# Tensor-engine filler matmuls and a per-tile split of the third column group at the layer boundary

A Trainium2 kernel in raw Bass, reviewed for correctness before it was run.

## The reference

~~~python
import math
import jax, jax.numpy as jnp
from jax import lax
import numpy as np
D_MODEL = 2048
BATCH = 1
SEQ = 256
DEPTH = 2
EXPAND = 2
W_MIX = EXPAND * D_MODEL
W_CONV = W_MIX // 2
CONV_GROUPS = 16
CONV_WIDTH = 3
N_RET_HEADS = 8
W_RET = W_MIX - W_CONV
RET_DV = W_RET // N_RET_HEADS
RET_DK = RET_DV // 2
W_QK = N_RET_HEADS * RET_DK
RET_CHUNK = 128
ROPE_THETA = 10000.0
NORM_EPS = 1e-6
W_IN_SPLITS = (W_CONV, W_CONV, W_CONV, W_CONV, W_QK, W_QK, W_RET, W_RET)
W_IN_TOTAL = sum(W_IN_SPLITS)
kernel_name = "hybrid_shortconv_retention_parallel_heads"
def _rmsnorm(x, gain):
    xf = x.astype(jnp.float32)
    y = xf * lax.rsqrt(jnp.mean(xf * xf, axis=-1, keepdims=True) + NORM_EPS)
    return (y * gain.astype(jnp.float32)).astype(x.dtype)
def _rope(t, positions):
    half = t.shape[-1] // 2
    inv_freq = ROPE_THETA ** (-jnp.arange(half, dtype=jnp.float32) / half)
    ang = positions.astype(jnp.float32)[..., None] * inv_freq
    cos, sin = jnp.cos(ang)[:, :, None, :], jnp.sin(ang)[:, :, None, :]
    tf = t.astype(jnp.float32)
    t1, t2 = tf[..., :half], tf[..., half:]
    return jnp.concatenate([t1 * cos - t2 * sin, t1 * sin + t2 * cos], axis=-1)
def _causal_short_conv(u, w):
    s = u.shape[1]
    up = jnp.pad(u, ((0, 0), (CONV_WIDTH - 1, 0), (0, 0)))
    return sum(w[k] * up[:, k:k + s] for k in range(CONV_WIDTH))
def _retention_chunkwise(q, k, v):
    b, s, h, dk = q.shape
    dv = v.shape[-1]
    n = s // RET_CHUNK
    log_gamma = jnp.log(1.0 - 2.0 ** (-5.0 - jnp.arange(h, dtype=jnp.float32)))
    idx = jnp.arange(RET_CHUNK, dtype=jnp.float32)
    diff = idx[:, None] - idx[None, :]
    decay_in = jnp.where(diff[None] >= 0,
                         jnp.exp(jnp.maximum(diff, 0.0)[None] * log_gamma[:, None, None]), 0.0)
    zeta = jnp.exp((RET_CHUNK - 1 - idx)[:, None] * log_gamma[None])
    xi = jnp.exp((idx + 1.0)[:, None] * log_gamma[None])
    gamma_chunk = jnp.exp(RET_CHUNK * log_gamma)
    qc = q.reshape(b, n, RET_CHUNK, h, dk)
    kc = k.reshape(b, n, RET_CHUNK, h, dk)
    vc = v.reshape(b, n, RET_CHUNK, h, dv)
    scores = jnp.einsum('bnihd,bnjhd->bnhij', qc, kc) * decay_in[None, None]
    inner = jnp.einsum('bnhij,bnjhe->bnihe', scores, vc)
    kv = jnp.einsum('bnjhd,bnjhe->bnhde', kc * zeta[None, None, :, :, None], vc)
    def step(state, kv_i):
        return gamma_chunk[None, :, None, None] * state + kv_i, state
    _, states_prev = lax.scan(step, jnp.zeros((b, h, dk, dv), jnp.float32), jnp.moveaxis(kv, 1, 0))
    states_prev = jnp.moveaxis(states_prev, 0, 1)
    cross = jnp.einsum('bnihd,bnhde->bnihe', qc, states_prev) * xi[None, None, :, :, None]
    return (inner + cross).reshape(b, s, h, dv)
def _head_groupnorm(y, gain):
    mu = jnp.mean(y, axis=-1, keepdims=True)
    var = jnp.mean(jnp.square(y - mu), axis=-1, keepdims=True)
    yn = (y - mu) * lax.rsqrt(var + NORM_EPS)
    return yn.reshape(y.shape[0], y.shape[1], -1) * gain.astype(jnp.float32)
def _mixer_layer(x, c, positions, norm_pre, norm_post, w_ada, b_ada, w_in, conv_w, gn_gain, w_out):
    b, s, _ = x.shape
    mod = jax.nn.silu(c) @ w_ada + b_ada
    shift, scale, gate = jnp.split(mod, 3, axis=-1)
    h = _rmsnorm(x, norm_pre) * (1.0 + scale[:, None, :]) + shift[:, None, :]
    z = h @ w_in
    offs = list(np.cumsum(W_IN_SPLITS)[:-1])
    gb, gcin, u, g_c, q, k, v, g_r = jnp.split(z, offs, axis=-1)
    y_conv = gb * _causal_short_conv(gcin * u, conv_w)
    y_conv = y_conv * jax.nn.silu(g_c)
    q = _rope(q.reshape(b, s, N_RET_HEADS, RET_DK), positions)
    k = _rope(k.reshape(b, s, N_RET_HEADS, RET_DK), positions) * (RET_DK ** -0.5)
    v = v.reshape(b, s, N_RET_HEADS, RET_DV).astype(jnp.float32)
    ret = _head_groupnorm(_retention_chunkwise(q, k, v), gn_gain).astype(x.dtype)
    y_ret = ret * jax.nn.silu(g_r)
    o = jnp.concatenate([y_conv, y_ret], axis=-1) @ w_out
    return x + gate[:, None, :] * _rmsnorm(o, norm_post)
def setup_inputs(seed: int = 0) -> dict:
    key = jax.random.key(seed)
    ks = jax.random.split(key, 12)
    f32 = jnp.float32
    x = jax.random.normal(ks[0], (BATCH, SEQ, D_MODEL), f32)
    c = jax.random.normal(ks[1], (BATCH, D_MODEL), f32)
    offset = jax.random.randint(ks[2], (BATCH, 1), 0, 1024, dtype=jnp.int32)
    positions = jnp.arange(SEQ, dtype=jnp.int32)[None, :] + offset
    norm_pre = 1.0 + 0.05 * jax.random.normal(ks[3], (DEPTH, D_MODEL), f32)
    norm_post = 1.0 + 0.05 * jax.random.normal(ks[4], (DEPTH, D_MODEL), f32)
    w_ada = 0.1 * D_MODEL ** -0.5 * jax.random.normal(ks[5], (DEPTH, D_MODEL, 3 * D_MODEL), f32)
    b_ada = 0.01 * jax.random.normal(ks[6], (DEPTH, 3 * D_MODEL), f32)
    w_in = D_MODEL ** -0.5 * jax.random.normal(ks[7], (DEPTH, D_MODEL, W_IN_TOTAL), f32)
    conv_w = CONV_WIDTH ** -0.5 * jax.random.normal(ks[8], (DEPTH, CONV_WIDTH, W_CONV), f32)
    gn_gain = 1.0 + 0.05 * jax.random.normal(ks[9], (DEPTH, W_RET), f32)
    w_out = W_MIX ** -0.5 * jax.random.normal(ks[10], (DEPTH, W_MIX, D_MODEL), f32)
    return {"x": x, "c": c, "positions": positions, "norm_pre": norm_pre, "norm_post": norm_post,
            "w_ada": w_ada, "b_ada": b_ada, "w_in": w_in, "conv_w": conv_w,
            "gn_gain": gn_gain, "w_out": w_out}
def reference(x, c, positions, norm_pre, norm_post, w_ada, b_ada, w_in, conv_w, gn_gain, w_out):
    for l in range(DEPTH):
        x = _mixer_layer(x, c, positions, norm_pre[l], norm_post[l], w_ada[l], b_ada[l],
                         w_in[l], conv_w[l], gn_gain[l], w_out[l])
    return x
_drawn_inputs = setup_inputs
def setup_inputs(seed=0):
    import zlib
    import numpy as np
    out = dict(_drawn_inputs(seed))
    spreads = {}
    factors = {'norm_pre': 6.423, 'norm_post': 8.0, 'b_ada': 3.971, 'gn_gain': 200.0}
    for name, (base, spread) in spreads.items():
        noise = np.random.default_rng([zlib.crc32(name.encode()), seed]).standard_normal(out[name].shape)
        drawn = base * np.exp(spread * noise) if base else spread * noise
        out[name] = __import__('jax').numpy.asarray(drawn.astype(out[name].dtype))
    for name, factor in factors.items():
        out[name] = (out[name] * factor).astype(out[name].dtype)
    return out
~~~

## The kernel before

This version passed the check below.

Parts that the change does not touch are left out, as marked.

~~~python
import math
from collections import namedtuple
from contextlib import ExitStack
from itertools import chain
import numpy as np
import concourse.bass as bass
from concourse import mybir
F32 = mybir.dt.float32
F32R = mybir.dt.float32r
I32 = mybir.dt.int32
ALU = mybir.AluOpType
ACT = mybir.ActivationFunctionType
P = 128
D = 2048
S = 256
LAYERS = 2
KT = D // P
NT = S // P
W_CONV = 2048
HEADS = 8
DK, DV = 128, 256
HALF = DK // 2
W_QK = HEADS * DK
CONV_K = 3
EPS = 1e-6
COL_GB, COL_GC, COL_U, COL_G = 0, W_CONV, 2 * W_CONV, 3 * W_CONV
COL_Q = 4 * W_CONV
COL_V = COL_Q + 2 * W_QK
COL_GR = COL_V + HEADS * DV
BLK = 512
TILES = BLK // P
CK = 4
GROUPS = KT // CK
TURNS = 4
NB = D // BLK
OUT_CH = 2 * D // (CK * P)
SLOTS = 4
RING = 4
COL = 32
QK, VV, GR, GC, UU, GG, GB = range(7)
BLOCKS = 7
BLOCK_COL = {VV: COL_V, GR: COL_GR, GC: COL_GC, UU: COL_U, GG: COL_G, GB: COL_GB}
OUT_ORDER = (0, 1, 2, 4, 5, 6, 7, 3)
PRM_B, PRM_PRE, PRM_GN, PRM_C, PRM_CW = 0, 96, 128, 160, 176
PRM = 272
Chunk = namedtuple("Chunk", "out l j b g q first last")
def chunk_table():
    table, q = [], 0
    for g in range(GROUPS):
        for b in range(BLOCKS):
            table.append(Chunk(False, 0, 0, b, g, q, True, True))
            q += 1
    for l in range(LAYERS):
        for j in range(1 if l == 0 else 0, TURNS):
            for b in range(BLOCKS):
                for g in range(GROUPS):
                    table.append(Chunk(False, l, j, b, g, q, g == 0, g == GROUPS - 1))
                q += 1
        for nb in range(NB):
            for w in range(OUT_CH):
                table.append(Chunk(True, l, nb, 0, w, q, w == 0, w == OUT_CH - 1))
            q += 1
    return table
CH = chunk_table()
AT_IN = {(c.l, c.j, c.b, c.g): n for n, c in enumerate(CH) if not c.out}
AT_OUT = {(c.l, c.j, c.g): n for n, c in enumerate(CH) if c.out}
FRONT = GROUPS * BLOCKS
NEXT = AT_IN[1, 0, 0, 0]
BY_TILES = [(AT_OUT[l, NB - 1, OUT_CH - 2], AT_OUT[l, NB - 1, OUT_CH - 1]) for l in range(LAYERS)] + [(NEXT, NEXT + 1)]
IN_RING = [(n, h) for n in range(len(CH)) if n != NEXT for h in range(2)]
RING_NO = {nh: u for u, nh in enumerate(IN_RING)}
UNITS = [(0, g, half, None) for g in range(GROUPS) for half in range(2)]
UNITS += [(1, g, None, i) for i in range(NT) for g in range(2)]
UNITS += [(1, g, half, None) for g in range(2, GROUPS) for half in range(2)]
UNIT = {u: k for k, u in enumerate(UNITS)}
COLUMNS = [(0, g, None) for g in range(GROUPS)] + [(1, g, i) for i in range(NT) for g in range(2)]
COLUMNS += [(1, g, None) for g in range(2, GROUPS)]
COLUMN = {u: k for k, u in enumerate(COLUMNS)}
FRONT_AFTER = [2, 2, 2, 2, 1, 1, 1] + [2, 1, 1, 1, 1, 1, 1] + [2, 1, 1, 1, 0, 0, 0] + [0] * BLOCKS
Steps_at = namedtuple("Steps_at", "rope radd trq qkt v scores p inner stats sgr yn mult tr yrhi yrlo"
                      " gcopy cu trc y0 conv sg gate trg ymul yhi ylo")
USUAL = Steps_at(rope=5, radd=6, trq=6, qkt=8, v=9, scores=7, p=9, inner=9, stats=11, sgr=13, yn=13, mult=14,
                 tr=14, yrhi=16, yrlo=17, gcopy=17, cu=21, trc=21, y0=23, conv=24, sg=25, gate=29, trg=29,
                 ymul=31, yhi=32, ylo=33)
FIRST = Steps_at(rope=2, radd=3, trq=4, qkt=6, v=3, scores=6, p=8, inner=9, stats=11, sgr=7, yn=13, mult=13,
                 tr=17, yrhi=19, yrlo=20, gcopy=99, cu=8, trc=9, y0=11, conv=12, sg=9, gate=10, trg=21,
                 ymul=23, yhi=24, ylo=25)
ALL_TURNS = LAYERS * TURNS
def base(t):
    return AT_IN[0, 0, 0, GROUPS - 1] if t == 0 else AT_IN[t // TURNS, t % TURNS, 0, 0]
def steps(t):
    return FIRST if t == 0 else USUAL
ADA = [(part, g) for g in range(GROUPS) for part in (1, 0)]
ADA_CHUNKS = [[base(t) + s for s in at] for t, at in (
    (1, (11, 13, 15, 17)), (1, (20, 22, 23, 25)), (2, (0, 1, 2, 4)), (2, (7, 8, 10, 12)),
    (2, (15, 16, 18, 19)), (2, (22, 23, 25, 26)), (3, (2, 4, 7, 8)), (3, (12, 13, 15, 16)))]
ADA_SUM = [base(t) + s for t, s in ((1, 18), (1, 26), (2, 5), (2, 12), (2, 20), (2, 27), (3, 10), (3, 18))]
GATE_CHUNKS, GATE_SUM, GATE_AT = (0, 2, 4, 5), 6, 7
def front_at(n, i):
    g, at = divmod(2 * GROUPS + sum(FRONT_AFTER[:n]) + i, 2 * GROUPS)
    return g, at
def on_vector(k, kc):
    return k >= 2 and kc % 2 == 1
def front_done(k, kc):
    if k < 2:
        return GROUPS * k + kc + 1
    return (0 if on_vector(k, kc) else 2 * GROUPS) + GROUPS // 2 * (k - 2) + kc // 2 + 1
def load_table():
    table = []
    def front(g, part, kc):
        table.append(("front", 2 * g + (1 - part), kc))
    for part in (1, 0):
        for kc in range(GROUPS):
            front(0, part, kc)
    for n, c in enumerate(CH):
        for m, at in enumerate(ADA_CHUNKS):
            if n in at:
                table.append(("ada", m, at.index(n)))
        if c.out and c.g in GATE_CHUNKS:
            table.append(("gate", NB * c.l + c.j, GATE_CHUNKS.index(c.g)))
        table.append(("w", n, 0))
        if n < FRONT:
            for i in range(FRONT_AFTER[n]):
                g, at = front_at(n, i)
                front(g, 1 - at // GROUPS, at % GROUPS)
    return table
LOADS = load_table()
PLACE = {what: i for i, what in enumerate(LOADS)}
def stage_values():
    at, out = [0] * SLOTS, []
    for i, (kind, n, _) in enumerate(LOADS):
        at[i % SLOTS] += 32 if kind == "w" and not CH[n].out and CH[n].b == QK else 16
        out.append(at[i % SLOTS])
    return out
STAGED = stage_values()
def build(nc, x, c, positions, norm_pre, norm_post, w_ada, b_ada, w_in, conv_w, gn_gain, w_out,
          consts, decay, out):
    ctx = ExitStack()
    with ctx:
        top = [-(-nc.sbuf_base // 64) * 64]
        def place(name, shape, dt=F32, at=None):
            offset = top[0] if at is None else at
            t = nc.alloc_sbuf_tensor_at(name, shape, dt, offset=offset)
            if at is None:
                size = 4
                for n in shape[1:]:
                    size *= n
                top[0] += -(-size // 32) * 32
            return t, offset
        def sb(name, shape, dt=F32):
            return place(name, shape, dt)[0]
        def sem(name):
            return ctx.enter_context(nc.semaphore(name))
        H, at_h = place("H", [P, KT, 2 * S], F32R)
        YC, at_yc = place("YC", [P, KT, 2 * S], F32R)
        YR, at_yr = place("YR", [P, KT, 2 * S], F32R)
        xt = sb("xt", [P, NT, D])
        stage = sb("stage", [P, SLOTS, CK, BLK])
        w_hi = sb("w_hi", [P, RING, 2, BLK], F32R)
        w_lo = sb("w_lo", [P, RING, 2, BLK], F32R)
        R1, R2, R3 = (sb(f"R{i}", [P, 4, S]) for i in (1, 2, 3))
        R4, at_r4 = place("R4", [P, 4, S])
        v_sb = sb("v_sb", [P, NT, BLK])
        dec = sb("dec", [P, 2, S])
        cos_t = sb("cos_t", [P, NT, HALF])
        sin_t = sb("sin_t", [P, NT, HALF])
        acc = sb("acc", [P, BLK])
        diag = sb("diag", [P, NT, P])
        ident = sb("ident", [P, P + HALF])
        ones = sb("ones", [P, P])
        prm = sb("prm", [P, PRM])
        mod = sb("mod", [P, LAYERS, 2 * KT])
        ga = sb("ga", [P, LAYERS, KT])
        c_silu = sb("c_silu", [P, KT])
        stats = sb("stats", [P, 4, 6])
        mv = sb("mv", [P, 4, 2])
        rs4 = sb("rs4", [P, 4])
        nb4 = sb("nb4", [P, 4])
        ssq = sb("ssq", [P, NT, NB])
        xsq = sb("xsq", [P, NT, 2])
        var2 = sb("var2", [P, 2 * NT])
        rs2 = sb("rs2", [P, 2 * NT])
        mhalf = sb("mhalf", [P, 4])
        pos_i = sb("pos_i", [P, NT], I32)
        pos_f = sb("pos_f", [P, NT])
        assert top[0] <= nc.sbuf_usable_end, top
        rows, _ = place("rows", [P, 2, D], F32, at_h)
        og, _ = place("og", [P, NT, D], F32, at_h + 4 * 2 * D)
        part, _ = place("part", [P, BLOCKS, NT, BLK], F32, at_yc)
        next_hi, _ = place("next_hi", [P, 2, 2, BLK], F32R, at_yr)
        next_lo, _ = place("next_lo", [P, 2, 2, BLK], F32R, at_yr + 4 * 4 * BLK)
        acc2, _ = place("acc2", [P, BLK], F32, at_yr + 4 * KT * S)
        c_cols, _ = place("c_cols", [P, KT, COL], F32, at_r4)
        def wide(t):
# ... lines 195 to 197 left out
        def psum(name):
            return ctx.enter_context(nc.psum_tensor(name, [P, NT, BLK], F32))
        Z = [psum("Z0"), psum("Z1")]
        A, B = psum("A"), psum("B")
# ... lines 202 to 230 left out
        s_xt = sem("x_transposed")
        s_tmp = sem("h_full")
        s_hhi = sem("h_hi_done")
        s_h = sem("h_split")
# ... lines 235 to 338 left out
        def _(sp):
            def rows_of(w, kc):
                return w[kc * CK * P:(kc + 1) * CK * P, :].rearrange("(a p) n -> p a n", p=P)
            for i in range(NT):
                sp.dma_start(xt[:, i, :], x[0, i * P:(i + 1) * P, :]).then_inc(s_x, 16)
            for i, (kind, n, kc) in enumerate(LOADS):
                slot = i % SLOTS
                if i >= SLOTS:
# ... lines 347 to 351 left out
                    else:
                        before = sum(a in ("ada", "gate") for a, _, _ in LOADS[:i - SLOTS])
                        sp.wait_ge(s_adac, before + 1)
                dst = stage[:, slot, :, :]
                if kind == "front":
                    part_, g = 1 - n % 2, n // 2
                    col = part_ * D + g * BLK
                    sp.dma_start(dst, rows_of(w_ada[0, :, :], kc)[:, :, col:col + BLK]).then_inc(s_stage[slot], 16)
                elif kind == "ada":
                    part_, g = ADA[n]
                    col = part_ * D + g * BLK
                    sp.dma_start(dst, rows_of(w_ada[1, :, :], kc)[:, :, col:col + BLK]).then_inc(s_stage[slot], 16)
                elif kind == "gate":
                    col = 2 * D + (n % NB) * BLK
                    sp.dma_start(dst, rows_of(w_ada[n // NB, :, :], kc)[:, :, col:col + BLK])\
                        .then_inc(s_stage[slot], 16)
                else:
# ... lines 369 to 374 left out
                    if ch.out:
                        src = rows_of(w_out[ch.l, :, :], OUT_ORDER[ch.g])[:, :, ch.j * BLK:(ch.j + 1) * BLK]
                        sp.dma_start(dst, src).then_inc(s_stage[slot], 16)
                    elif ch.b == QK:
                        src = rows_of(w_in[ch.l, :, :], ch.g)
                        for part_ in range(2):
                            col = COL_Q + part_ * W_QK + ch.j * 2 * DK
                            sp.dma_start(dst[:, :, part_ * 2 * DK:(part_ + 1) * 2 * DK],
                                         src[:, :, col:col + 2 * DK]).then_inc(s_stage[slot], 16)
                    else:
                        col = BLOCK_COL[ch.b] + ch.j * BLK
                        sp.dma_start(dst, rows_of(w_in[ch.l, :, :], ch.g)[:, :, col:col + BLK])\
                            .then_inc(s_stage[slot], 16)
                    if n == 4:
# ... lines 389 to 393 left out
            for i in range(NT):
                for piece in range(2):
                    sp.wait_ge(s_xn, 4 + 2 * i + piece + 1)
                    cols = slice(piece * D // 2, (piece + 1) * D // 2)
                    sp.dma_start(out[0, i * P:(i + 1) * P, cols], xt[:, i, cols]).then_inc(s_out, 16)
            sp.wait_ge(s_out, 16 * 2 * NT)
        @block.scalar
        def _(act):
            N = nc.scalar
# ... lines 403 to 408 left out
            def h_unit(l, g, half, i):
                act.wait_ge(s_ga, GROUPS * l + g + 1)
                act.wait_ge(s_xt, COLUMN[l, g, i] + 1)
                if GROUPS * l + g >= 2:
                    before = GROUPS * l + g - 2
                    act.wait_ge(s_h, group_units(before // GROUPS, before % GROUPS))
                for t in unit_tiles(half):
                    k = 4 * g + t
                    src = xt_bank(l, g)[:, :, t * P:(t + 1) * P]
                    dst = tmp_buf(g)[:, t, :].rearrange("p (i n) -> p i n", i=NT)
                    if i is not None:
                        src, dst = src[:, i, :], dst[:, i, :]
                    ins = N.activation(dst, src, ACT.Identity, bias=mod[:, l, k:k + 1], scale=ga[:, l, k:k + 1])
                ins.then_inc(s_tmp, 1)
            def h_full(l, g):
                for half in range(2):
# ... lines 425 to 438 left out
            def x_squares(i):
                for piece in range(2):
                    act.wait_ge(s_xn, 2 * i + piece + 1)
                    junk = wide((R2, R4)[piece]) if i == 0 else part[:, piece, :, :].rearrange("p a s -> p (a s)")
                    N.activation(junk, xt[:, i, piece * D // 2:(piece + 1) * D // 2], ACT.Square,
                                 accum_out=xsq[:, i, piece:piece + 1]).then_inc(s_xsq, 1)
            act.dma_start(ident[:, :], consts).then_inc(s_par, 16)
# ... lines 446 to 463 left out
            for i in range(NT):
                N.activation(part[:, 2 * i:2 * i + 2, :, :].rearrange("p a b c -> p (a b c)"), xt[:, i, :], ACT.Square,
                             accum_out=xsq[:, i, 0:1]).then_inc(s_xsq, 1)
            h_full(0, 0)
# ... lines 468 to 554 left out
        def _(dve):
            V = nc.vector
# ... lines 557 to 596 left out
            def h_split(l, g, half, i=None):
                k, lo = unit_tiles(half), tokens(i)
                tmp = tmp_buf(g)[:, k.start:k.stop, lo]
                k, hi = slice(4 * g + k.start, 4 * g + k.stop), slice(S + lo.start, S + lo.stop)
                unit = UNIT[l, g, half, i]
                dve.wait_ge(s_tmp, unit + 1)
                V.tensor_copy(H[:, k, lo], tmp).then_inc(s_hhi, 1)
                dve.wait_ge(s_hhi, unit + 1)
# ... lines 605 to 613 left out
            def gated(l, nb, i):
# ... lines 615 to 617 left out
                dve.wait_ge(s_sq, 2 * (NB * l + nb) + i + 1)
                V.tensor_tensor(og[:, i, nb * BLK:(nb + 1) * BLK], zz[:, i, :], wide(R1)[:, 0:BLK], ALU.mult)\
                    .then_inc(s_og if i == 0 else z_free(CH[AT_OUT[l, nb, 0]].q)[0], 1)
            def gate_row(l, nb):
                dve.wait_ge(s_rows, 32 * (l + 1))
                dve.wait_ge(s_gsum, NB * l + nb + 1)
                cols = slice(nb * BLK, (nb + 1) * BLK)
                me.then(V.tensor_tensor(wide(R1)[:, 0:BLK], B[:, 0, :], rows[:, 0, cols], ALU.add))
                me.wait()
                V.tensor_tensor(wide(R1)[:, 0:BLK], wide(R1)[:, 0:BLK], rows[:, 1, cols], ALU.mult)\
                    .then_inc(s_gp, 1)
            def o_end(l, i):
                gated(l, NB - 1, i)
                variance(ssq[:, i, :], i)
            def x_new(l, i, piece):
# ... lines 633 to 638 left out
                cols = slice(piece * D // 2, (piece + 1) * D // 2)
                V.scalar_tensor_tensor(xt[:, i, cols], og[:, i, cols], rs2[:, i:i + 1], xt[:, i, cols],
                                       ALU.mult, ALU.add).then_inc(s_xn, 1)
            def x_end(i):
# ... lines 643 to 688 left out
            for n, ch in enumerate(CH):
# ... lines 690 to 692 left out
                if n - 2 >= BLOCKS and n - 2 < FRONT:
# ... lines 694 to 697 left out
                    else:
                        dve.wait_ge(s_fin, n - 2 - 2 * BLOCKS + 1)
                    dst = v_sb[:, :, :] if (was.g, was.b) == (GROUPS - 1, VV) else part[:, was.b, :, :]
                    V.tensor_tensor(dst, Z[n % 2][:, :, :], part[:, was.b, :, :], ALU.add).then_inc(s_fin, 1)
                if n == NEXT + 1:
                    x_end(0)
# ... lines 704 to 832 left out
                        if t == 0:
                            dve.wait_ge(s_fin, 3 * BLOCKS - BLOCKS + GB + 1)
                        else:
                            dve.wait_ge(s_pe, z_done(t, GB))
                            dve.wait_ge(s_trc, t + 1)
                        dve.wait_ge(*taken(t, GG))
                        V.tensor_tensor(gate_buf(t), z_of(t, GB), sg_buf(t), ALU.mult).then_inc(taken(t, GB)[0], 1)
                    if s == at.ymul:
                        dve.wait_ge(s_trg, t + 1)
                        dve.wait_ge(s_cv, t + 1)
                        V.tensor_tensor(R4[:, :, :], gate_bank(t), R4[:, :, :], ALU.mult).then_inc(s_ym, 1)
                    if s == at.ylo:
                        dve.wait_ge(s_yhi, t + 1)
                        k = slice(4 * (t % TURNS), 4 * (t % TURNS) + 4)
                        V.tensor_tensor(YC[:, k, S:2 * S], R4[:, :, :], YC[:, k, 0:S].bitcast(F32), ALU.subtract)\
                            .then_inc(s_ylo, 1)
            for i in range(NT):
                o_end(1, i)
                for piece in range(2):
                    x_new(1, i, piece)
        @block.gpsimd
        def _(pool):
            G = nc.gpsimd
            me = Chain(pool, s_pd)
            def step(ins):
                me.then(ins)
                me.wait()
            def rstd(k, cols):
                pool.wait_ge(s_var, k)
                G.tensor_tensor(rs2[:, cols], var2[:, cols], mhalf[:, cols], ALU.pow).then_inc(s_pow, 1)
            step(G.memset(mhalf[:, :], -0.5))
            rstd(1, slice(NT, 2 * NT))
            ang, u, m = (wide(R2)[:, i * NT * HALF:(i + 1) * NT * HALF] for i in range(3))
            pool.wait_ge(s_pos, 16 * NT)
            pool.wait_ge(s_par, 16 * 10)
            step(G.tensor_copy(pos_f[:, :], pos_i[:, :]))
            for i in range(NT):
                step(G.tensor_scalar(ang[:, i * HALF:(i + 1) * HALF], ident[:, P:P + HALF], pos_f[:, i:i + 1], None,
                                     ALU.mult))
            turn = 2 * math.pi
            c1 = round(turn * 2 ** 9) / 2 ** 9
            c2 = round((turn - c1) * 2 ** 21) / 2 ** 21
            c3 = turn - c1 - c2
            whole = 1.5 * 2 ** 23
            for scale in (2.0 ** 20, 2.0 ** 10, 1.0):
                step(G.tensor_scalar(m, ang, 1.0 / (turn * scale), None, ALU.mult))
                step(G.tensor_scalar(m, m, whole, None, ALU.add))
                step(G.tensor_scalar(m, m, whole, None, ALU.subtract))
                for piece in (c1, c2, c3):
                    step(G.tensor_scalar(u, m, piece * scale, None, ALU.mult))
                    step(G.tensor_tensor(ang, ang, u, ALU.subtract))
            edge = float(np.nextafter(np.float32(math.pi), np.float32(0)))
            step(G.tensor_scalar(ang, ang, edge, None, ALU.min))
            step(G.tensor_scalar(ang, ang, -edge, None, ALU.max))
            pool.sem_inc(s_ang, 1)
            pool.wait_ge(s_sin, 2)
            half_angle = cos_t[:, :, :]
            step(G.tensor_tensor(half_angle, half_angle, half_angle, ALU.mult))
            step(G.tensor_scalar(half_angle, half_angle, -2.0, 1.0, ALU.mult, ALU.add))
            pool.sem_inc(s_tab, 1)
            for t in range(ALL_TURNS):
                pool.wait_ge(s_mv, t + 1)
                if t:
                    pool.wait_ge(s_yn, t)
                me.then(G.tensor_scalar(rs4[:, :], mv[:, :, 1], EPS, None, ALU.add))
                me.wait()
                me.then(G.tensor_tensor(rs4[:, :], rs4[:, :], mhalf[:, :], ALU.pow))
                me.then(G.tensor_scalar(nb4[:, :], mv[:, :, 0], -1.0, None, ALU.mult))
                me.wait()
                G.tensor_tensor(nb4[:, :], nb4[:, :], rs4[:, :], ALU.mult).then_inc(s_rs, 1)
                if t == TURNS - 1:
                    for i in range(NT):
                        rstd(2 + 2 * i, slice(i, i + 1))
                        rstd(3 + 2 * i, slice(NT + i, NT + i + 1))
            for i in range(NT):
                rstd(6 + i, slice(i, i + 1))
        @block.tensor
        def _(pe):
            T = nc.tensor
            I = ident[:, 0:P]
            def z_wait(n):
                ch = CH[n]
                if not ch.first or ch.q < 2:
                    return
                if ch.q - 2 < BLOCKS:
                    pe.wait_ge(s_part, ch.q - 1)
                elif ch.q - 2 < FRONT:
                    pe.wait_ge(s_fin, ch.q - 1 - BLOCKS)
                else:
                    pe.wait_ge(*z_free(ch.q - 2))
            def products(n, h, i):
                ch = CH[n]
                z = Z[ch.q % 2]
                for a in (2 * h, 2 * h + 1):
                    if ch.out:
                        k = CK * OUT_ORDER[ch.g] + a
                        y, k = (YC, k) if k < KT else (YR, k - KT)
                    else:
                        y, k = H, CK * ch.g + a
                    hh, hl = y[:, k, i * P:(i + 1) * P], y[:, k, S + i * P:S + (i + 1) * P]
                    hi, lo = w_bufs(n, h)
                    wh, wl = hi[:, a % 2, :], lo[:, a % 2, :]
                    stop = ch.last and a == CK - 1
                    T.matmul(z[:, i, :], hh, wh, start=ch.first and a == 0, stop=False)
                    T.matmul(z[:, i, :], hh, wl, start=False, stop=False)
                    ins = T.matmul(z[:, i, :], hl, wh, start=False, stop=stop)
                if i == 0 and ch.out and ch.last and h == 1:
                    ins.then_inc(s_o0, 1)
                if i == NT - 1:
                    ins.then_inc(s_pe, 1)
            def by_tiles(pair):
                z_wait(pair[0])
                for i in range(NT):
                    for n in pair:
                        if n == NEXT + 1 and i == 0:
                            pe.wait_ge(s_diag, 2 + 2)
                            for g in range(2):
                                x_columns(1, g, 1)
                        if n == NEXT + 1 and i == 1:
                            pe.wait_ge(s_tmp, group_units(1, 0))
                            x_columns(1, 2)
                        for h in range(2):
                            if n >= NEXT and not CH[n].out:
                                pe.wait_ge(s_h, UNIT[1, n - NEXT, None, i] + 1)
                            if i == 0:
                                pe.wait_ge(s_lo, 2 * n + h + 1)
                            products(n, h, i)
            def front_chunk(k, kc):
                i = PLACE["front", k, kc]
                pe.wait_ge(s_stage[i % SLOTS], STAGED[i])
                if kc == 0 and k >= 2:
                    pe.wait_ge(s_mod, k - 1)
                for a in range(CK):
                    last = GROUPS - 1 if k < 2 else GROUPS - 2
                    ins = T.matmul(A[COL * a:COL * (a + 1), k % 2, :], c_cols[:, CK * kc + a, :],
                                   stage[:, i % SLOTS, a, :], start=kc == 0, stop=kc == last)
                ins.then_inc(s_front, 1)
            def over_partitions(bank, src=acc):
                for t in range(TILES):
                    ins = T.matmul(bank[:, 2 * t:2 * t + 2], src[:, t * P:(t + 1) * P], ones[:, 0:2],
                                   start=True, stop=True)
                ins.then_inc(s_sum, 1)
            def x_columns(l, g, tile=None):
                for i in range(NT) if tile is None else (tile,):
                    for t in range(4):
                        k = 4 * g + t
                        ins = T.matmul(xt_bank(l, g)[:, i, t * P:(t + 1) * P], xt[:, i, k * P:(k + 1) * P],
                                       diag[:, i, :], start=True, stop=True)
                ins.then_inc(s_xt, 1)
            def turned(dst, src):
                for e in range(4):
                    for i in range(NT):
                        ins = T.transpose(dst[:, e, i * P:(i + 1) * P], src[:, i, e * P:(e + 1) * P], I)
                return ins
            pe.wait_ge(s_par, 16 * 10)
            for i, n in enumerate((80, 96, 96)):
                src = (1, 0, 2)[i]
                T.transpose((Z[0], Z[0], Z[1])[i][:, i % 2, 0:n], R1[0:n, src, 0:P], ident[0:n, 0:n]).then_inc(s_tp, 1)
            pe.wait_ge(s_cs, 2)
            for k in range(2):
                for kc in range(GROUPS):
                    front_chunk(k, kc)
                pe.wait_ge(s_row, k + 1)
                over_partitions(A[:, k % 2, :], front_acc(k))
                if k == 0:
                    pe.wait_ge(s_diag, 2)
                    x_columns(0, 0)
            for n, ch in enumerate(CH):
                if n == NEXT:
                    pe.wait_ge(s_diag, 2 + 1)
                    for g in range(2):
                        x_columns(1, g, 0)
                for pair in BY_TILES:
                    if n == pair[1]:
                        by_tiles(pair)
                if n not in chain(*BY_TILES):
                    z_wait(n)
                    for h in range(2):
                        if not ch.out and ch.b == QK and ch.j == 0:
                            pe.wait_ge(s_h, UNIT[ch.l, ch.g, h, None] + 1)
                        if ch.out and ch.j == 0 and h == 0:
                            g = OUT_ORDER[ch.g]
                            pe.wait_ge(s_ylo if g < GROUPS else s_yrlo, TURNS * ch.l + g % GROUPS + 1)
                        pe.wait_ge(s_lo, 2 * n + h + 1)
                        for i in range(NT):
                            products(n, h, i)
                if n < FRONT and ch.g < GROUPS - 1:
                    for i in range(FRONT_AFTER[n]):
                        g, at = front_at(n, i)
                        if not on_vector(2 * g + at // GROUPS, at % GROUPS):
                            front_chunk(2 * g + at // GROUPS, at % GROUPS)
                    if ch.b == 1:
                        pe.wait_ge(s_tmp, group_units(0, ch.g))
                        x_columns(0, ch.g + 1)
                    if ch.b in (3, 5):
                        k = 2 * (ch.g + 1) + (ch.b == 5)
                        pe.wait_ge(s_row, k + 1)
                        over_partitions(A[:, k % 2, :], front_acc(k))
                if n == NEXT + 1:
                    pe.wait_ge(s_tmp, group_units(1, 1))
                    x_columns(1, 3)
                for m, at_n in enumerate(ADA_SUM):
                    if n == at_n:
                        pe.wait_ge(s_adac, GROUPS * (m + 1))
                        pe.wait_ge(s_mod, 2 * GROUPS + m)
                        t, s = max((t, n - base(t)) for t in turn_of(n))
                        if s < USUAL.scores:
                            pe.wait_ge(s_ym, t)
                        elif s < USUAL.tr:
                            pe.wait_ge(s_p, t + 1)
                        else:
                            pe.wait_ge(s_yrlo, t + 1)
                        over_partitions(A[:, 0, :])
                if ch.out and ch.g == GATE_SUM:
                    m = NB * ch.l + ch.j
                    pe.wait_ge(s_adac, GROUPS * (2 * GROUPS + m + 1))
                    pe.wait_ge(s_cv, TURNS * (ch.l + 1))
                    if m:
                        pe.wait_ge(s_gp, m)
                    T.matmul(B[:, 0, :], ones[:, :], acc[:, :], start=True, stop=True).then_inc(s_gsum, 1)
                for t in turn_of(n):
                    at, s = steps(t), n - base(t)
                    if s == at.trq:
                        pe.wait_ge(s_rope, t + 1)
                        if t == 0:
                            pe.wait_ge(s_tmp, group_units(0, GROUPS - 1))
                        else:
                            pe.wait_ge(s_cv, t)
                            pe.wait_ge(s_yn, t)
                        if t == TURNS:
                            pe.wait_ge(s_tmp, group_units(1, GROUPS - 1))
                        turned(four(B), tok(R1)).then_inc(s_trq, 1)
                    if s == at.scores:
                        pe.wait_ge(s_qkt, t + 1)
                        if t:
                            pe.wait_ge(s_ym if t > 1 else s_cv, t)
                        pe.wait_ge(s_mod, 2 * GROUPS + sum(m_at + 2 <= n for m_at in ADA_SUM))
                        for h in range(2):
                            q, k = R3[:, h, :], R3[:, 2 + h, :]
                            T.matmul(A[:, h, 0:S], k[:, 0:P], q, start=True, stop=True)
                            ins = T.matmul(A[:, h, S:S + P], k[:, P:S], q[:, P:S], start=True, stop=True)
                        ins.then_inc(s_sc, 1)
                    if s == at.inner:
                        pe.wait_ge(s_p, t + 1)
                        if t == 0:
                            pe.wait_ge(s_fin, 3 * BLOCKS - BLOCKS + VV + 1)
                        else:
                            pe.wait_ge(*taken(t, VV))
                        for h in range(2):
                            v0, v1 = (v_sb[:, i, h * DV:(h + 1) * DV] for i in range(NT))
                            p = p_buf(t)
                            T.matmul(B[:, h, 0:DV], p[:, h, 0:P], v0, start=True, stop=True)
                            T.matmul(B[:, h, DV:2 * DV], p[:, h, P:2 * P], v0, start=True, stop=False)
                            ins = T.matmul(B[:, h, DV:2 * DV], p[:, h, 2 * P:3 * P], v1, start=False, stop=True)
                        ins.then_inc(s_in, 1)
                    if s == at.tr:
                        pe.wait_ge(s_mult, t + 1)
                        pe.wait_ge(s_p, t + 1 if t else 2)
                        pe.wait_ge(s_mod, 2 * GROUPS + sum(m_at + 2 <= n for m_at in ADA_SUM))
                        if t == 1:
                            pe.wait_ge(s_yrlo, 1)
                        turned(four(A), yn_buf(t)).then_inc(s_tr, 1)
                    if s == at.trc:
                        pe.wait_ge(*taken(t, UU))
                        if t:
                            pe.wait_ge(s_yn, t + 1)
                        else:
                            pe.wait_ge(s_p, 1)
                        if t == 1:
                            pe.wait_ge(s_ym, 1)
                        turned(cu_bank(t), cu_buf(t)).then_inc(s_trc, 1)
                    if s == at.trg:
                        pe.wait_ge(*taken(t, GB))
                        pe.wait_ge(s_yrlo if t else s_yn, t + 1 if t else 2)
                        pe.wait_ge(s_mod, 2 * GROUPS + sum(m_at + 2 <= n for m_at in ADA_SUM))
                        turned(gate_bank(t), gate_buf(t)).then_inc(s_trg, 1)
def constants():
    f = (np.float32(10000.0) ** (-np.arange(HALF, dtype=np.float32) / np.float32(HALF))).astype(np.float32)
    cst = np.zeros((P, P + HALF), np.float32)
    cst[:, :P] = np.eye(P, dtype=np.float32)
    cst[:, P:] = f[None, :]
    gamma = 1.0 - 2.0 ** (-5.0 - np.arange(HEADS))
    diff = np.arange(S)[None, :] - np.arange(P)[:, None]
    dec = np.where(diff[None] >= 0, gamma[:, None, None] ** np.maximum(diff, 0)[None], 0.0) * DK ** -0.5
    dec = dec.reshape(TURNS, 2, P, S).transpose(0, 2, 1, 3)
    return cst, np.ascontiguousarray(dec.astype(np.float32))
_INS = ["x", "c", "positions", "norm_pre", "norm_post", "w_ada", "b_ada", "w_in", "conv_w", "gn_gain", "w_out"]
def kernel(**inputs):
# ... lines 1121 to 1124 left out
    for name in _INS:
        a = np.ascontiguousarray(inputs[name])
        arrays[f"in_{name}"] = a
        args.append(nc.dram_tensor(f"in_{name}", a.shape, mybir.dt.from_np(a.dtype), kind="ExternalInput").ap())
    for name, a in zip(("consts", "decay"), constants()):
        arrays[name] = a
        args.append(nc.dram_tensor(name, a.shape, F32, kind="ExternalInput").ap())
    args.append(nc.dram_tensor("out", (1, S, D), F32, kind="ExternalOutput").ap())
# ... lines 1133 to 1136 left out
~~~

## The change

The change aims to keep the tensor engine busy while it waits for normalisation results at the start and between the two layers. A helper, `bridge`, issues identity matmuls on `xt` into PSUM banks that real work soon overwrites with `start=True`. Column group 2 of layer 1 is also split by token tile, so its tile 0 half is issued as soon as the activation engine has drained group 0's tile 0 bank. `COLUMNS` and `COLUMN` are rebuilt so that waits on `s_xt` follow the new order.

~~~diff
--- before.py
+++ after.py
@@ -72,11 +72,11 @@
 UNITS = [(0, g, half, None) for g in range(GROUPS) for half in range(2)]
 UNITS += [(1, g, None, i) for i in range(NT) for g in range(2)]
 UNITS += [(1, g, half, None) for g in range(2, GROUPS) for half in range(2)]
 UNIT = {u: k for k, u in enumerate(UNITS)}
-COLUMNS = [(0, g, None) for g in range(GROUPS)] + [(1, g, i) for i in range(NT) for g in range(2)]
-COLUMNS += [(1, g, None) for g in range(2, GROUPS)]
+COLUMNS = [(0, g, None) for g in range(GROUPS)] + [(1, g, i) for i in range(NT) for g in range(3)] + [(1, 3, None)]
 COLUMN = {u: k for k, u in enumerate(COLUMNS)}
+COLUMN[1, 2, None] = COLUMN[1, 2, NT - 1]
 FRONT_AFTER = [2, 2, 2, 2, 1, 1, 1] + [2, 1, 1, 1, 1, 1, 1] + [2, 1, 1, 1, 0, 0, 0] + [0] * BLOCKS
 Steps_at = namedtuple("Steps_at", "rope radd trq qkt v scores p inner stats sgr yn mult tr yrhi yrlo"
                       " gcopy cu trc y0 conv sg gate trg ymul yhi ylo")
 USUAL = Steps_at(rope=5, radd=6, trq=6, qkt=8, v=9, scores=7, p=9, inner=9, stats=11, sgr=13, yn=13, mult=14,
@@ -944,14 +944,15 @@
                 z_wait(pair[0])
                 for i in range(NT):
                     for n in pair:
                         if n == NEXT + 1 and i == 0:
+                            bridge(B[:, 1, :], 2)
                             pe.wait_ge(s_diag, 2 + 2)
                             for g in range(2):
                                 x_columns(1, g, 1)
                         if n == NEXT + 1 and i == 1:
                             pe.wait_ge(s_tmp, group_units(1, 0))
-                            x_columns(1, 2)
+                            x_columns(1, 2, 1)
                         for h in range(2):
                             if n >= NEXT and not CH[n].out:
                                 pe.wait_ge(s_h, UNIT[1, n - NEXT, None, i] + 1)
                             if i == 0:
@@ -966,8 +967,11 @@
                     last = GROUPS - 1 if k < 2 else GROUPS - 2
                     ins = T.matmul(A[COL * a:COL * (a + 1), k % 2, :], c_cols[:, CK * kc + a, :],
                                    stage[:, i % SLOTS, a, :], start=kc == 0, stop=kc == last)
                 ins.then_inc(s_front, 1)
+            def bridge(dst, times):
+                for _ in range(times):
+                    T.matmul(dst, I, xt[:, 0, 0:BLK], start=True, stop=True)
             def over_partitions(bank, src=acc):
                 for t in range(TILES):
                     ins = T.matmul(bank[:, 2 * t:2 * t + 2], src[:, t * P:(t + 1) * P], ones[:, 0:2],
                                    start=True, stop=True)
@@ -996,13 +1000,18 @@
                 over_partitions(A[:, k % 2, :], front_acc(k))
                 if k == 0:
                     pe.wait_ge(s_diag, 2)
                     x_columns(0, 0)
+            bridge(Z[0][:, 0, :], 4)
             for n, ch in enumerate(CH):
                 if n == NEXT:
+                    z_wait(n)
+                    bridge(Z[ch.q % 2][:, 0, :], 2)
                     pe.wait_ge(s_diag, 2 + 1)
                     for g in range(2):
                         x_columns(1, g, 0)
+                    pe.wait_ge(s_tmp, UNIT[1, 0, None, 0] + 1)
+                    x_columns(1, 2, 0)
                 for pair in BY_TILES:
                     if n == pair[1]:
                         by_tiles(pair)
                 if n not in chain(*BY_TILES):
~~~

## The check

The check is the build for the chip, then a run in the instruction-level simulator with its race detector on. The run must end, and the outputs must be finite and agree with the reference within bounds. The ways it can end:

A. it passes
B. a data race: two accesses to the same memory (SBUF, PSUM or DRAM) that nothing orders, a PSUM bank conflict among them
C. a semaphore race: a wait that different increments can meet, or an increment or clear that is not ordered with a wait and can change what the wait sees
D. deadlock or hang: instructions wait on each other for ever, whether the build finds the cycle, the simulator stops, or the run times out
E. NaN or inf turns up in an output or on the way
F. wrong values: finite, but they differ from the reference by more than the check allows
G. a read of memory that was never written or still holds another tile's data, or an access out of bounds
H. the build refuses the kernel: no space, an operand or instruction that the hardware rules do not allow, or a check of the builder such as low-precision accumulation
I. the chip stops the program with an error

## The review, before the run

**Column counts.** The new `COLUMNS` numbers layer 0 as 0–3. Then come (1,0,0)=4, (1,1,0)=5, (1,2,0)=6, (1,0,1)=7, (1,1,1)=8, (1,2,1)=9 and (1,3,None)=10. The tensor engine issues groups 0, 1, 2 for tile 0 at `NEXT`, then groups 0, 1, 2 for tile 1 inside `by_tiles`, then group 3. Each `x_columns` call increments `s_xt` once, so the order matches. `COLUMN[1, 2, None]` aliases 9, so `h_unit` waits for 10, which covers both halves.

**Bank reuse by group 2.** The old waits imply that groups 0 and 2 share a PSUM tensor. `x_columns(1, 2, 0)` waits for `UNIT[1, 0, None, 0] + 1` = 9, so the activation engine has finished reading tile 0 of group 0. Tile 1 still waits for `group_units(1, 0)`. It reads the upper columns of `xt[:, 0, :]` and `diag[:, 0, :]`, both covered by `s_diag >= 3`. Safe.

**Deadlock.** Layer 1's tile 0 products already needed that same `h_unit` through `s_h`. `z_wait(n)` is only moved earlier; it needs the gating of output block 2, which does not depend on `NEXT`. No cycle.

**Bridge destinations.**
- `Z[0][:, 0, :]` before the main loop was last used by a parameter transpose. The wait on `s_cs` follows that readout in all likelihood, and chunk 0 overwrites the bank with `start=True`.
- `Z[ch.q % 2][:, 0, :]` at `NEXT` is protected by `z_wait(n)`.
- `B[:, 1, :]` was last read in turn 3, before the `s_ylo`/`s_yrlo` waits of the first output block. The gate sums use only `B[:, 0, :]`. Safe.

**Operands.** The matmul is fp32, K=128, M=128, N=512, which is one full bank. The `ones` by `acc` gate sum already has this shape. The closure order of `bridge` is harmless.

**Bridge source.** Every bridge reads `xt[:, 0, 0:BLK]`.
- The first call follows `s_diag >= 2`, so x is loaded, and no writer is near.
- The call in `by_tiles` follows `s_diag >= 3`, after tile 0's update.
- The call at `NEXT` stands before `pe.wait_ge(s_diag, 2 + 1)`.

In that window the vector engine must update tile 0 through `x_new`. It writes `xt[:, i, cols]`; for tile 0, piece 0 that is columns 0–1023. The bridge reads columns 0–511 of the same rows.

Reader after writer: after `s_o0` is signalled, the tensor engine runs only the tile 1 products of the last output pair. These have no `s_lo` wait, because that wait is under `if i == 0`. Then comes `z_wait(NEXT)`. Its target is `ch.q - 2`, output block 2, released by `gated(0, 2, 1)`. That precedes the final block's gating, variance, rstd and `x_new`, so it proves nothing about the new x.

Writer after reader: the bridge carries no `then_inc`, and the next thing the tensor engine does is wait for `s_diag >= 3`, which itself depends on `x_new`. So no wait hidden in `x_new` can be satisfied by anything after the bridge. Increments before it, such as `s_o0` and the last `s_pe`, do not cover it.

Neither direction is ordered. The old `x_columns` read `xt` only after `s_diag`; the filler moved a read of the same bytes ahead of that wait. The product is discarded, so the numbers would stay right, but the race detector looks at the accesses. Reading a constant that nobody rewrites would remove the conflict.

**Least trusted place:** `bridge(Z[ch.q % 2][:, 0, :], 2)` before the `s_diag` wait at `NEXT`, for its `xt` operand.

A 0.10, B 0.83, C 0.01, D 0.02, E 0.005, F 0.01, G 0.01, H 0.01, I 0.005

Forecast: B.

## The result

The version failed with a data race.

~~~text
RaceCondition: Single-core race (core 0)
WRITE(xt_52) without proper synchronization with prior op READ(xt_52) which is PE instruction #3813, but this WRITE is only synchronized with PE instructions through #3787.
Prior Instruction I-9892 :  PE Matmult out=[dt.float32@Z1_set:[[1024, 128], [1, 512]]] in=[dt.float32@xt_52_set:[[4096, 128], [1, 512]], dt.float32@ident_66_set:[[192, 128], [1, 128]]] start_tensor_calc=True stop_tensor_calc=True tile_size=(128, 128) tile_position=(0, 0) 
Current Instruction I-4384 : DVE TensorScalarPtr wait:S[o_gated]>=4 out=[dt.float32@xt_52_set:[[4096, 128], [1, 1024]]] in=[dt.float32@og_84_set:[[4096, 128], [1, 1024]], dt.float32@rs2_79_set:[[4, 128], [1, 1]], dt.float32@xt_52_set:[[4096, 128], [1, 1024]]] op0=AluOpType.mult reverse0=False op1=AluOpType.add reverse1=False apply_transpose=False is_tensor_scalar_addr=False is_scalar_tensor_tensor=True is_tensor_tensor_scan=False negate_second_output=False  update:S[x_new]++1
~~~

## The repair

A later version passed the same check. Against the failing version:

~~~diff
--- before.py
+++ after.py
@@ -939,19 +939,19 @@
                 if i == 0 and ch.out and ch.last and h == 1:
                     ins.then_inc(s_o0, 1)
                 if i == NT - 1:
                     ins.then_inc(s_pe, 1)
             def by_tiles(pair):
                 z_wait(pair[0])
                 for i in range(NT):
                     for n in pair:
                         if n == NEXT + 1 and i == 0:
-                            bridge(B[:, 1, :], 2)
+                            bridge(B[:, 1, :], 4)
                             pe.wait_ge(s_diag, 2 + 2)
                             for g in range(2):
                                 x_columns(1, g, 1)
                         if n == NEXT + 1 and i == 1:
                             pe.wait_ge(s_tmp, group_units(1, 0))
                             x_columns(1, 2, 1)
                         for h in range(2):
                             if n >= NEXT and not CH[n].out:
                                 pe.wait_ge(s_h, UNIT[1, n - NEXT, None, i] + 1)
@@ -964,19 +964,19 @@
                 if kc == 0 and k >= 2:
                     pe.wait_ge(s_mod, k - 1)
                 for a in range(CK):
                     last = GROUPS - 1 if k < 2 else GROUPS - 2
                     ins = T.matmul(A[COL * a:COL * (a + 1), k % 2, :], c_cols[:, CK * kc + a, :],
                                    stage[:, i % SLOTS, a, :], start=kc == 0, stop=kc == last)
                 ins.then_inc(s_front, 1)
             def bridge(dst, times):
                 for _ in range(times):
-                    T.matmul(dst, I, xt[:, 0, 0:BLK], start=True, stop=True)
+                    T.matmul(dst[:, 0:2 * P], I, prm[:, 0:2 * P], start=True, stop=True)
             def over_partitions(bank, src=acc):
                 for t in range(TILES):
                     ins = T.matmul(bank[:, 2 * t:2 * t + 2], src[:, t * P:(t + 1) * P], ones[:, 0:2],
                                    start=True, stop=True)
                 ins.then_inc(s_sum, 1)
             def x_columns(l, g, tile=None):
                 for i in range(NT) if tile is None else (tile,):
                     for t in range(4):
                         k = 4 * g + t
@@ -995,23 +995,23 @@
             pe.wait_ge(s_cs, 2)
             for k in range(2):
                 for kc in range(GROUPS):
                     front_chunk(k, kc)
                 pe.wait_ge(s_row, k + 1)
                 over_partitions(A[:, k % 2, :], front_acc(k))
                 if k == 0:
                     pe.wait_ge(s_diag, 2)
                     x_columns(0, 0)
-            bridge(Z[0][:, 0, :], 4)
+            bridge(Z[0][:, 0, :], 8)
             for n, ch in enumerate(CH):
                 if n == NEXT:
                     z_wait(n)
-                    bridge(Z[ch.q % 2][:, 0, :], 2)
+                    bridge(Z[ch.q % 2][:, 0, :], 4)
                     pe.wait_ge(s_diag, 2 + 1)
                     for g in range(2):
                         x_columns(1, g, 0)
                     pe.wait_ge(s_tmp, UNIT[1, 0, None, 0] + 1)
                     x_columns(1, 2, 0)
                 for pair in BY_TILES:
                     if n == pair[1]:
                         by_tiles(pair)
                 if n not in chain(*BY_TILES):
~~~

## Which parts matter

Each of these was run through the same check:

- only the part of the repair at lines 948 to 948 (from `bridge(B[:, 1, :], 2)`) of the failing version: failed with a data race, as before
- only the part of the repair at lines 973 to 973 (from `T.matmul(dst, I, xt[:, 0, 0:BLK], start=True, stop=True)`) of the failing version: passed the check
- only the part of the repair at lines 1004 to 1004 (from `bridge(Z[0][:, 0, :], 4)`) of the failing version: failed with a data race, as before
- only the part of the repair at lines 1008 to 1008 (from `bridge(Z[ch.q % 2][:, 0, :], 2)`) of the failing version: failed with a data race, as before

## Why

The racing read comes from the helper the change added:

`T.matmul(dst, I, xt[:, 0, 0:BLK], start=True, stop=True)`

The call that matters is `bridge(Z[ch.q % 2][:, 0, :], 2)` at `n == NEXT`, which stands before `pe.wait_ge(s_diag, 2 + 1)`.

The tool text identifies that call. The prior operation reads 512 columns of `xt` against 128 columns of `ident` and writes 512 columns of `Z1`. The front uses q 0–27, three turns of seven blocks use 28–48, and the four output blocks use 49–52. So `CH[NEXT].q` is 53, and `Z[53 % 2]` is `Z1`. The other two calls write `Z[0]` and `B`, and `x_columns` writes only 128 columns at a time.

The current operation is the vector engine's `scalar_tensor_tensor` in `x_new`, with 1024 columns out and an update of `x_new`. Its wait is `S[o_gated]>=4`. Read as `s_og`, which `gated` increments once per block for tile 0, four increments mean that layer 0's last block is gated for tile 0. The message prints no offset, but only piece 0 of tile 0 (columns 0–1023) overlaps the bridge's columns 0–511.

The numbers give the order. The tool says the write is synchronised with the tensor engine through #3787, while the read is #3813, 26 later. `s_o0` is incremented by the last tile 0 matmul of the final output pair. After it come tile 1's products: 2 chunks × 2 halves × 2 rows × 3 matmuls = 24. The remaining two are either both bridge matmuls, or the `z_wait` and the first bridge matmul, depending on whether a wait is numbered. Either way #3787 fits the `s_o0` matmul. The chain to `x_new` for tile 0 runs through that increment and covers nothing after it.

The opposite order is not enforced either. `z_wait(n)` waits for block q 51 to be released, which precedes the last block's gating and says nothing about the new x. The bridge has no `then_inc`. The next tensor-engine increment is in `x_columns`, behind the `s_diag` wait for the new x. The old code first read `xt` in this place only after that wait.

The curing line is the new body of `bridge`:

`T.matmul(dst[:, 0:2 * P], I, prm[:, 0:2 * P], start=True, stop=True)`

Its run alone passed. The filler now reads `prm`, so the read of bytes that `x_new` rewrites is gone. That cures the conflict and does not merely silence the check. The narrower width goes with `prm`, which has only 272 columns, too few for a 512-column read.

The three count changes (2 to 4, 4 to 8, 2 to 4) have nothing to do with the fault. Each alone failed with a data race as before. They double the number of matmuls as the width halves, so the streamed columns stay the same.

Some points stay open. The body of `square` and the waits of `x_new` are left out, so the path from `s_o0` to the write is inferred from the numbers. Moving the old bridge after the `s_diag` wait should also order the read, but would no longer fill that wait; not run.

## On a chip

The missing order is real on a chip: the Trainium skill's page "Trainium Architecture — The Big Picture" says engines run in parallel and that unsynchronised access to the same memory is a real hazard. By the code, though, the outputs would probably stay right, because the bridge only reads `xt` and its product in `Z1` is discarded when the next chunk's first matmul writes the same bank with `start=True`. No hardware run is shown.

## The review in hindsight

The review was right in letter, place and operand. The deciding step was to ask what the filler reads, after clearing what it writes: "the bridge carries no `then_inc`, and the next thing the tensor engine does is wait for `s_diag >= 3`". It closed both directions: `z_wait` targets output block 2 and so proves nothing about the new x, and increments before the bridge, `s_o0` among them, do not cover it. The tool's gap from #3787 to #3813 agrees with that account.

It also cleared the other two calls, and the run that changed only the helper's operand line is consistent with its remark that a constant source would remove the conflict. The forecast has no real flaw. Counting `CH[NEXT].q` as 53 would have named the bank `Z1` before the run.

## What to carry to other kernels

A filler instruction whose result is thrown away still makes real accesses, so check the order of its inputs as carefully as its destination. When an instruction is placed ahead of an existing wait, list every buffer it reads and look for a writer that the wait was holding apart. An increment on an earlier instruction does not cover a later read on the same engine; check that the read waits for the writer, or that the writer waits on an increment attached to the read or to work that completes after it, or that the source is data that is not being rewritten.
